# A change to a kernel

A Trainium2 kernel in Tile. Each change is traced through the code before it is run; then its result is given, and at the end why.

## The inputs

From the reference program:

~~~python
D_MODEL = 1024
BATCH = 1
SEQ = 256
DEPTH = 2
HEAD_DIM = 64
A_HEADS = 8
A_KV_HEADS = 2
A_GROUP = A_HEADS // A_KV_HEADS
A_WINDOW = 128
A_BLOCK = 128
A_BAND_BLOCKS = 3
B_HEADS = 8
GRID_W = 64
B_MAX_ROWS = 8
B_WIN_C = 16
B_QBLOCK_C = 16
B_KBAND_C = 32
FFN_HIDDEN = -(-8 * D_MODEL // (3 * 256)) * 256
ROPE_THETA = 10000.0
EPS = 1e-6
NEG = -1e30
A_Q_W = A_HEADS * HEAD_DIM
A_KV_W = A_KV_HEADS * HEAD_DIM
B_W = B_HEADS * HEAD_DIM
IN_WIDTHS = [A_Q_W, A_KV_W, A_KV_W, B_W, B_W, B_W, D_MODEL, D_MODEL]
IN_COLS = sum(IN_WIDTHS)
IN_SPLITS = np.cumsum(IN_WIDTHS)[:-1].tolist()
N_HEADS_A = 8
HEAD_DIM_A = 64
D_A = N_HEADS_A * HEAD_DIM_A
ATTN_PATTERNS = ((128, 1), (512, 4), (2048, 16))
ATTN_BLOCK = 128
NUM_BUCKETS = 32
MAX_DISTANCE = 2048
N_HEADS_M = 4
HEAD_DIM_M = 128
D_M = N_HEADS_M * HEAD_DIM_M
CONV_K = 4
MLSTM_CHUNK = 128
P_IN = 3 * D_A + 2 * D_M
D_FF = 2816
N_EXPERTS = 8
TOP_K = 2
D_FF_E = 3584
N_DENSE = (DEPTH + 1) // 2
N_MOE = DEPTH // 2
def setup_inputs(seed=0):
    out = dict(first_inputs(seed))
    for name, value in second_inputs(seed + 1).items():
        if name != "x":
            out[name + "_2"] = value
    return out
def setup_inputs(seed=0):
    import zlib
    import numpy as np
    out = dict(_drawn_inputs(seed))
    spreads = {}
    factors = {'attn_norm_g': 7.415,
     'q_norm_a': 8.0,
     'k_norm_a': 8.0,
     'sink_a': 8.0,
     'q_norm_b': 8.0,
     'k_norm_b': 8.0,
     'rel_bias_b': 2.836,
     'rel_bias_2': 3.507,
     'b_gate_2': 8.0,
     'conv_b_2': 8.0,
     'm_norm_g_2': 25.453,
     'router_b_2': 8.0}
    for name, (base, spread) in spreads.items():
        noise = np.random.default_rng([zlib.crc32(name.encode()), seed]).standard_normal(out[name].shape)
        drawn = base * np.exp(spread * noise) if base else spread * noise
        out[name] = __import__('jax').numpy.asarray(drawn.astype(out[name].dtype))
    for name, factor in factors.items():
        out[name] = (out[name] * factor).astype(out[name].dtype)
    return out
~~~

## The kernel

This version passes the check below. Parts that the changes do not touch are left out, as marked.

~~~python
import contextlib
import math
import numpy as np
import concourse.bass as bass
import concourse.tile as tile
from concourse import mybir
# ... lines 7 to 12 stand in the diff
S, D, NL, FF, FE, NE = 256, 1024, 2, 2816, 3584, 8
NEG = -1e30
ALPHA = (2.0 * NL) ** 0.25
TWO_PI = 2.0 * math.pi
MAGIC = 12582912.0
_BUFS = {
    "raw": 4, "wh": 5, "wl": 5, "s2": 24, "bc": 2, "tiny": 40, "mm": 4, "ax": 4,
# ... lines 20 to 26 stand in the diff
_BESIDE = 1
_POOL = 2
_EVERY = 10
_EXTRA = ["0", "1", "2", "s2"]
_LEAD = 4
_GROUPS = 1
_COLS = {}
def _constants():
    p = np.arange(128)
    cols = {}
    cols["ident"] = np.eye(128)
    cols["inv"] = np.tile((10000.0 ** (-np.arange(32, dtype=np.float64) / 32))[None, :], (128, 1))
    key = np.arange(S)[None, :]
    far = np.where(np.abs(key[:, :128] + 128 - p[:, None]) <= 128, 0.0, NEG)
    cols["mask"] = np.concatenate([far.T, np.zeros((128, 128)), far], axis=1)
    low = p[None, :] <= p[:, None]
    cols["cmask"] = np.where(low, 0.0, NEG)
    cols["cmaskT"] = np.where(low.T, 0.0, NEG)
    cols["upper"] = (p[:, None] <= p[None, :]).astype(float)
    cols["supper"] = (p[:, None] < p[None, :]).astype(float)
    cols["ones"] = np.ones((128, 128))
    cols["iota"] = np.tile(p[None, :] + 1.0, (128, 1))
    cols["fold"] = (p[:, None] % 8 == np.arange(8)[None, :]).astype(float)
    cols["rev8"] = np.tile((8.0 - np.arange(8))[None, :], (128, 1))
    at = 0
# ... lines 52 to 80 left out
class Weights:
    def __init__(self):
        self.pieces, self.parts = [], []
        self.size = {}
    def add(self, blocks, w, e):
        name = "wpre" if e is None else "wexp"
        per, sub = 2048 // w, 1024 // w
        for i in range(0, len(blocks), per):
            part = blocks[i : i + per]
            n = len(part)
            key = (name, e)
            at = self.size.get(key, 0)
            self.size[key] = at + 128 * n * w
            for j in range(0, n, sub):
                self.parts.append((len(self.pieces), j, min(sub, n - j)))
            self.pieces.append((name, e, at, n, w, part))
class Stream:
    def __init__(self, k, order, e=None):
        self.k, self.order, self.e = k, order, e
        self.used = self.split = self.loaded = self.over = 0
        self.raw, self.ready = {}, {}
        self.to_pool = 0
        self.done, self.held, self.lead = -1, True, _AHEAD
        self.slots, last, used = [], {}, {}
        ring, many = ["raw"] * _BUFS["raw"], {"raw": _BUFS["raw"], "s2": _GROUPS}
        wide = e is None
        for i, piece in enumerate(order.pieces):
            if wide and piece[0] == "wexp":
                ring, wide = _EXTRA + ring + ["bc"], False
            if i == len(order.pieces) - 12:
                ring = [a for a in ring if a != "bc"]
            a = ring.pop(0)
            ring.append(a)
            used[a] = used.get(a, -1) + 1
            slot = a, used[a] % many.get(a, 1)
            self.slots.append((a, last.get(slot, -1)))
            last[slot] = i
    def room(self, a, n, w):
        k = self.k
        if a == "raw":
            return [k.tl(k.ring, "raw", [128, n, w])], n
        if a == "bc":
            return [k.row(1024).rearrange("p (n w) -> p n w", w=w) for _ in range(2)], 1024 // w
        if a == "s2":
            return [k.s2(1, 512) for _ in range(n)], 1
        at = 2048 * int(a)
        return [k.wide[:, at : at + n * w].rearrange("p (n w) -> p n w", w=w)], n
    def load(self, upto):
        k = self.k
        while self.loaded < len(self.order.pieces) and (self.loaded < upto or self.slots[self.loaded][1] <= self.done):
            if self.held and self.slots[self.loaded][0] == "bc":
                return
            name, e, at, n, w, _ = self.order.pieces[self.loaded]
            size = 128 * n * w
            a = self.slots[self.loaded][0]
            if name == "wpre":
                src = k.io[name][at : at + size].rearrange("(p n c) -> p n c", p=128, n=n)
            else:
                e = self.e if e < 0 else e
                src = k.io[name][bass.ds(e, 1), at : at + size].rearrange("o (p n c) -> (o p) n c", p=128, n=n)
            tiles, per = self.room(a, n, w)
            for i, raw in enumerate(tiles):
                k.nc.sync.dma_start(raw, src[:, per * i : per * i + per])
            self.raw[self.loaded] = tiles, per
            self.loaded += 1
    def ahead(self, upto):
        k = self.k
        nc = k.nc
        parts = self.order.parts
        while self.split < min(upto, len(parts)):
            p, j, m = parts[self.split]
            e = self.order.pieces[p][1]
            self.load(p + 1)
            (tiles, per), w = self.raw[p], self.order.pieces[p][4]
            wh = k.tl(k.ring, "wh", [128, m, w], F32R)
            wl = k.tl(k.ring, "wl", [128, m, w], F32R)
# ... lines 157 to 159 left out
            for i in range(0, m, step):
                h, l = wh[:, i : i + step], wl[:, i : i + step]
                raw = tiles[(j + i) // per][:, (j + i) % per : (j + i) % per + step]
                nc.scalar.copy(h, raw)
                engine.tensor_tensor(l, raw, h.bitcast(F32), op=ALU.subtract)
            self.ready[self.split] = [(wh[:, i], wl[:, i]) for i in range(m)]
            self.split += 1
            if self.split == len(parts) or parts[self.split][0] != p:
# ... lines 168 to 177 left out
class Transposed:
    def __init__(self, k, make):
        self.k, self.make = k, make
        self.tiles = None
        self.gens, self.r, self.rh = {}, [None, None], [None, None]
    def parts(self):
        if self.tiles is None:
            k = self.k
            self.tiles = [k.tl(k.keep, tag, [128, 8, S], F32R) for tag in ("xTh", "xTl")]
        return self.tiles
    def feed(self, t, n):
        self.gens[t, n] = None
        self.gens[t, n] = self.k.go(self.make(t, n, self))
    def cut(self, t, n, src):
        hi, lo = (a[:, 4 * n : 4 * n + 4, 128 * t : 128 * t + 128] for a in self.parts())
        self.k.split_T(lambda i: src[:, 128 * i : 128 * i + 128], 4, hi, lo)
    def all(self):
        self.k.finish(*self.gens.values())
    def __call__(self, t, k):
        self.k.finish(self.gens[t, k // 4])
        hi, lo = self.parts()
        return hi[:, k, 128 * t : 128 * t + 128], lo[:, k, 128 * t : 128 * t + 128]
class Kernel:
    def __init__(self, tc, io, upto="all", orders=None):
        self.tc, self.nc, self.io = tc, tc.nc, io
# ... lines 203 to 205 left out
        self.order = self.orders[0]
        self.stream = None if self.dry else Stream(self, self.order)
        self.uid = 0
        self.ev = 0
        self.side = []
    def tl(self, pool, tag, shape, dt=F32):
        self.uid += 1
        if self.dry:
            return _Nothing()
        return pool.tile(list(shape), dt, tag=tag, name=f"{tag}_{self.uid}", bufs=_BUFS.get(tag, 1))
    def s2(self, *shape, dt=F32):
        return self.tl(self.work, "s2", [128, *shape], dt)
    def row(self, *shape):
        return self.tl(self.work, "bc", [128, *shape])
    def tiny(self, *shape):
        return self.tl(self.small, "tiny", [128, *shape])
    def ax(self, *shape):
        return self.tl(self.psum, "ax", [128, *shape])
    def mm(self, *shape):
        return self.tl(self.psum, "mm", [128, *shape])
    def c(self, name):
        a, b = _COLS[name]
        return self.cst[:, a:b]
    def bcast_row(self, dst, src, queue=None):
        (queue or self.nc.gpsimd).dma_start(dst, src.partition_broadcast(128))
    def go(self, gen):
        self.side.append(gen)
        self.step(gen)
        return gen
    def step(self, gen):
        try:
            next(gen)
        except StopIteration:
            self.side.remove(gen)
    def tick(self):
        for g in list(self.side):
            if g in self.side:
                self.step(g)
    def wait(self, name):
        for _ in range(_WAIT[name]):
            yield
    def until(self, *gens):
        while any(g in self.side for g in gens):
            yield
    def finish(self, *gens):
        for g in gens:
            while g in self.side:
                self.tick()
    def begin(self, blocks, w=512, e=None):
        if self.dry:
            self.order.add(blocks, w, e)
    def parts(self, n, w=512):
        sub = 1024 // w
        for j in range(0, n, sub):
            m = min(sub, n - j)
            yield j, ([(_Nothing(), _Nothing())] * m if self.dry else self.stream.next())
# ... lines 262 to 264 left out
    def mac(self, out, x, w, first, last):
        nc = self.nc
        (xh, xl), (wh, wl) = x, w
        nc.tensor.matmul(out, xh, wh, start=first, stop=False)
        nc.tensor.matmul(out, xh, wl, start=False, stop=False)
        nc.tensor.matmul(out, xl, wh, start=False, stop=last)
    def project(self, lhs, nk, cols, done, k0=0, w=512, outer=0):
# ... lines 272 to 274 left out
        def part(t, j, blocks):
            if out[t] is None:
                out[t] = self.mm(w)
            for i, b in enumerate(blocks):
# ... lines 279 to 285 left out
        gen = self.parts(nk, w)
        for _ in range(inner):
            j, blocks = next(gen)
# ... lines 289 to 291 left out
        rest = list(gen)
# ... lines 293 to 297 left out
    def project_T(self, xT, arr, l, c0, done):
        nc = self.nc
        self.begin([(128 * k, [(arr, (l,), c0, 512)]) for k in range(8)])
        out = [self.mm(2, S) for _ in range(2)]
        xT.all()
        hi, lo = xT.parts()
        for j, blocks in self.parts(8):
            for c in range(4):
                o = out[c // 2][:, c % 2]
                z = slice(128 * c, 128 * c + 128)
                for i, (wh, wl) in enumerate(blocks):
                    k = j + i
                    kw = dict(skip_group_check=True)
# ... lines 311 to 318 left out
    def evac(self, dst, src):
        nc = self.nc
        self.ev += 1
        if self.ev % 2:
            nc.scalar.copy(dst, src)
        else:
            nc.vector.tensor_copy(dst, src)
    def rstd(self, ss, shape, scale, eps):
        nc = self.nc
        r = self.tiny(*shape)
# ... lines 329 to 332 left out
    def split_T(self, src, n, hi, lo, scale=None):
        nc = self.nc
        ps = self.ax(n, 128)
        for i in range(n):
            nc.tensor.transpose(ps[:, i], src(i), self.c("ident"))
        if scale is None:
            nc.scalar.copy(hi, ps)
            nc.vector.tensor_tensor(lo, ps, hi.bitcast(F32), op=ALU.subtract)
        else:
            nc.scalar.activation(hi, ps, AF.Copy, scale=scale)
            nc.vector.scalar_tensor_tensor(lo, ps, scale, hi.bitcast(F32), op0=ALU.mult, op1=ALU.subtract)
    def to_T(self, src, n, dst):
        nc = self.nc
        ps = self.ax(n, 128)
        for i in range(n):
            nc.tensor.transpose(ps[:, i], src(i), self.c("ident"))
        self.evac(dst, ps)
    def plain(self, t, n, xT):
        z = slice(512 * n, 512 * n + 512)
        yield
        xT.cut(t, n, self.x[t][:, z])
    def scaled(self, g):
        ss = [self.tiny(2) for _ in range(2)]
        def f(t, n, xT):
            nc = self.nc
# ... lines 358 to 364 stand in the diff
                r = self.tl(self.small, "rms", [128, 2])
                nc.gpsimd.tensor_tensor(s[:, 0:1], s[:, 0:1], s[:, 1:2], op=ALU.add)
                nc.gpsimd.tensor_scalar(s[:, 0:1], s[:, 0:1], 1.0 / D, 1e-6, op0=ALU.mult, op1=ALU.add)
                nc.gpsimd.tensor_tensor(r[:, 0:1], s[:, 0:1], self.mhalf, op=ALU.pow)
                nc.gpsimd.tensor_scalar(r[:, 1:2], r[:, 0:1], 0.5, None, op0=ALU.mult)
                xT.r[t], xT.rh[t] = r[:, 0:1], r[:, 1:2]
            yield from self.wait("x")
            xT.cut(t, n, xg)
        return f
    def normed(self, g, b, routed=False):
        st = [self.tiny(2, 6) for _ in range(2)]
        def f(t, n, xT):
# ... lines 377 to 379 left out
            V.bn_stats(st[t][:, n], x[:, 512 * n : 512 * n + 512])
# ... lines 381 to 384 left out
            mv = self.tiny(2)
            V.bn_aggr(mv, st[t])
            r = self.rstd(mv[:, 1:2], (1,), 1.0, 1e-5)
            if t == 0 and not self.dry:
                self.stream.to_pool = _POOL
            Z = [slice(512 * i, 512 * i + 512) for i in range(2)]
            for z in Z:
                V.scalar_tensor_tensor(x[:, z], x[:, z], mv[:, 0:1], g[:, z], op0=ALU.subtract, op1=ALU.mult)
            for z in Z:
                V.scalar_tensor_tensor(x[:, z], x[:, z], r, b[:, z], op0=ALU.mult, op1=ALU.add)
            for i in range(2):
# ... lines 396 to 405 stand in the diff
            yield
    def rope_tables(self):
        nc = self.nc
        pos = self.tiny(2)
        V = nc.gpsimd
        V.tensor_copy(pos, self.pos)
        ang, n, nh, nl, t0 = [self.s2(2, 32) for _ in range(5)]
        def less(a, v):
            V.tensor_scalar(t0, a, v, None, op0=ALU.mult)
            V.tensor_tensor(ang, ang, t0, op=ALU.subtract)
# ... lines 416 to 418 left out
        V.tensor_scalar(n, n, MAGIC, None, op0=ALU.subtract)
        V.tensor_scalar(nh, n, 1.0 / 4096, MAGIC, op0=ALU.mult, op1=ALU.add)
        V.tensor_scalar(nh, nh, MAGIC, 4096.0, op0=ALU.subtract, op1=ALU.mult)
        V.tensor_tensor(nl, n, nh, op=ALU.subtract)
        rest, parts = TWO_PI, []
        for _ in range(4):
            m, e = math.frexp(rest)
            v = math.ldexp(round(math.ldexp(m, 11)), e - 11)
            parts.append(v)
            rest -= v
        for v in parts[:3]:
            for part in (nh, nl):
                less(part, v)
        less(n, parts[3])
        V.tensor_scalar(n, ang, 1.0 / TWO_PI, MAGIC, op0=ALU.mult, op1=ALU.add)
        V.tensor_scalar(n, n, MAGIC, None, op0=ALU.subtract)
        for v in parts:
            less(n, v)
        for _ in range(5):
            yield
        nc.vector.tensor_scalar(ang, ang, 3.1415925, -3.1415925, op0=ALU.min, op1=ALU.max)
        cos = self.tl(self.small, "cos", [128, 2, 32])
        sin = self.tl(self.small, "sin", [128, 2, 32])
        nsin = self.tl(self.small, "nsin", [128, 2, 32])
# ... lines 443 to 449 left out
    def rope_gains(self, g, scale):
        V = self.nc.vector
        gc = self.tl(self.small, "ropeg", [128, 2, 64])
        gs = self.tl(self.small, "ropeg", [128, 2, 64])
        for half in range(2):
            a = slice(32 * half, 32 * half + 32)
            b = slice(32 - 32 * half, 64 - 32 * half)
# ... lines 457 to 461 left out
    def head_norm(self, ps, nh, scale):
# ... lines 463 to 465 left out
        ss = self.tiny(nh)
# ... lines 467 to 476 left out
        V = self.nc.vector
# ... lines 478 to 486 left out
        V.tensor_tensor(out, qn, sw, op=ALU.add)
    def softmax_pair(self, t, h0, q, k, v, bias, nk, sink, o):
        nc = self.nc
        V = nc.vector
        nt = nk // 128
        ps = self.ax(2, nk)
# ... lines 493 to 496 left out
        yield from self.wait("s0")
        mx, nm, den = self.tiny(2), self.tiny(2), self.tiny(2)
# ... lines 499 to 506 left out
        yield from self.wait("s1")
        for i in range(2):
            nc.scalar.activation(P[:, i], P[:, i], AF.Exp, bias=nm[:, i : i + 1], accum_out=den[:, i : i + 1])
        if sink is not None:
            es = self.tiny(2)
            V.tensor_tensor(es, sink[:, h0 : h0 + 3 : 2], mx, op=ALU.subtract)
# ... lines 513 to 515 left out
        yield from self.wait("s2")
        pt = ps.rearrange("p a (b c) -> p (a b) c", c=128)
        PT = P.rearrange("p a (b c) -> p (a b) c", c=128)
        for i in range(2 * nt):
            nc.tensor.transpose(pt[:, i], PT[:, i], self.c("ident"))
        self.evac(PT, pt)
        yield from self.wait("s3")
# ... lines 523 to 527 left out
    def attention(self, deps, q, k, v, bias, nk, sink, y, beside=None):
        yield from self.until(*deps())
        yield from self.wait("a")
        jobs = [(t, h0) for t in range(2) for h0 in (0, 1, 4, 5)]
        live = []
        o, left = {}, {0: 4, 1: 4}
        while jobs or live:
            for item in list(live):
                t, gen = item
                try:
                    next(gen)
                except StopIteration:
                    live.remove(item)
                    left[t] -= 1
                    if left[t] == 0:
                        self.go(self.heads_out(o[t], y, t))
            if jobs and len(live) < (_BESIDE if beside in self.side else _PAIRS):
# ... lines 545 to 547 left out
                gen = self.softmax_pair(t, h0, q, k, v, bias, nk(t), sink, o[t])
# ... lines 549 to 553 left out
    def heads_out(self, o, y, t):
        y[t] = None
        yield from self.wait("o")
# ... lines 557 to 560 left out
    def ffn(self, xT, gate_up, down, first, nxt):
# ... lines 562 to 567 left out
        for seg in (6, 5):
            uT = {}
            def hidden(j, t, ps):
# ... lines 571 to 577 left out
                yield from self.wait("u")
# ... lines 579 to 592 left out
            last = done + seg == nj
# ... lines 594 to 604 left out
    def branches(self, G, which, l):
        V = self.nc.vector
        for br, (wait, y, arr, side) in enumerate(which):
            def lhs(t, k):
                self.finish(wait)
# ... lines 610 to 619 left out
    def mix(self, G, t, n):
        yield from self.wait("mix")
# ... lines 622 to 632 left out
    def first_block(self, l, xT, nxt, heads):
        nc = self.nc
        V = nc.vector
        io = self.io
# ... lines 637 to 644 left out
        G = [self.tl(self.keep, f"gate{t}", [128, 2 * D]) for t in range(2)]
# ... lines 646 to 650 left out
        def prep_q(t, ps):
# ... lines 652 to 659 left out
            yield from self.wait("q")
# ... lines 661 to 664 left out
        def prep_k(t, ps):
# ... lines 666 to 671 left out
            yield from self.wait("k")
# ... lines 673 to 679 left out
        self.project(xT, 8, W(1792, 512), keep_v, outer=4)
        self.project(xT, 8, W(0, 512), later(prep_q))
        self.project(xT, 8, W(512, 256), later(prep_k), w=256)
# ... lines 683 to 692 left out
        def prep_b(dst, gain):
            def f(t, ps):
                qn = yield from self.head_norm(ps, 8, xT.r[t])
                V.tensor_tensor(qn, qn, gain[:, None].to_broadcast([128, 8, 64]), op=ALU.mult)
                yield from self.wait("b")
# ... lines 698 to 719 left out
        xT = Transposed(self, self.scaled(g))
# ... lines 721 to 729 left out
        V = nc.vector
        e, z, q, p = [self.tiny(*shape) for _ in range(4)]
        V.tensor_scalar(e, f, -1.0, None, op0=ALU.mult)
        V.tensor_tensor(e, e, f, op=ALU.min)
        nc.scalar.activation(e, e, AF.Exp)
        yield
        V.tensor_scalar(z, e, 2.0, None, op0=ALU.add)
        V.reciprocal(z, z)
        V.tensor_tensor(z, z, e, op=ALU.mult)
        V.tensor_tensor(q, z, z, op=ALU.mult)
# ... lines 740 to 745 left out
        V.tensor_tensor(p, p, z, op=ALU.mult)
        V.tensor_scalar(e, f, 0.0, None, op0=ALU.min)
        V.tensor_tensor(e, e, p, op=ALU.subtract)
        yield
        return e
    def conv(self, ps, taps, h, xx, wait):
        nc = self.nc
        V = nc.vector
# ... lines 754 to 761 left out
        V.scalar_tensor_tensor(a, th, 1.0, a, op0=ALU.add, op1=ALU.mult)
        xx[h] = d
    def mlstm(self, l, deps, xx, thz, mg, bif, wif, out):
        nc = self.nc
        V, T = nc.vector, nc.tensor
        sc = 128.0 ** -0.5
        wm = []
        for i in range(3):
            w = self.s2(4, 128)
            nc.gpsimd.dma_start(w, self.io["w_m"][l, :, 4 * i : 4 * i + 4])
            wm.append(w)
        yield from self.until(*deps)
        yield from self.wait("m0")
        xms, xcs = [xx[h][:, 0] for h in range(4)], [xx[h][:, 1] for h in range(4)]
        qk, vT = [], []
        for h in range(4):
            ps = self.ax(2, S)
            T.matmul(ps[:, 0], wm[0][:, h], xcs[h], start=True, stop=True)
            T.matmul(ps[:, 1], wm[1][:, h], xcs[h], start=True, stop=True)
            d = self.s2(2, S)
            nc.scalar.activation(d, ps, AF.Copy, scale=0.5)
            qk.append(d)
            yield from self.wait("m1")
        for h0 in range(0, 4, 2):
            ps, d = self.ax(2, S), self.s2(2, S)
            for h in range(2):
                T.matmul(ps[:, h], wm[2][:, h0 + h], xms[h0 + h], start=True, stop=True)
            nc.scalar.copy(d, ps)
            vT += [d[:, 0], d[:, 1]]
            yield from self.wait("m2")
        psg = self.ax(2, 8)
        for t in range(2):
            z = slice(128 * t, 128 * t + 128)
            for i in range(12):
                src = (qk[i % 4][:, 0], qk[i % 4][:, 1], vT[i % 4])[i // 4]
                T.matmul(psg[:, t], src[:, z], wif[:, i], start=i == 0, stop=i == 11)
        gi, gf = self.tiny(2, 4), self.tiny(2, 4)
        V.tensor_tensor(gi, psg[:, :, 0:4], bif[:, None, 0:4].to_broadcast([128, 2, 4]), op=ALU.add)
        V.tensor_tensor(gf, psg[:, :, 4:8], bif[:, None, 4:8].to_broadcast([128, 2, 4]), op=ALU.add)
        yield from self.wait("m3")
        vv = self.wide[:, 3072:5136].rearrange("p (n h d) -> p n h d", n=4, h=4)
        vx = []
        for t in range(2):
            ps = self.ax(4, 128)
            for h in range(4):
                T.matmul(ps[:, h], xms[h][:, 128 * t : 128 + 128 * t], wm[2][:, h], start=True, stop=True)
            d = vv[:, t]
            nc.gpsimd.memset(d[:, :, 128:129], 1.0)
            nc.scalar.copy(d[:, :, 0:128], ps)
            vx.append(d)
            yield from self.wait("m4")
        ps = self.ax(4, 128)
        for h in range(4):
            T.matmul(ps[:, h], xcs[h][:, 0:128], wm[1][:, h], start=True, stop=True)
        kt = self.s2(4, 128)
        nc.scalar.activation(kt, ps, AF.Copy, scale=0.5 * sc)
        lf = yield from self.log_sigmoid(gf, (2, 4))
        ps = self.ax(3, 4)
        for t in range(2):
            T.matmul(ps[:, t], self.c("upper"), lf[:, t], start=True, stop=True)
        T.matmul(ps[:, 2], self.c("ones"), lf[:, 0], start=True, stop=True)
        b, r, mp = self.tiny(3, 4), self.tiny(2, 4), self.tiny(2, 4)
        V.tensor_copy(b, ps)
        V.tensor_tensor(r, gi, b[:, 0:2], op=ALU.subtract)
        nc.gpsimd.memset(mp[:, 0], 0.0)
        yield from self.wait("m5")
        C = None
        for t in range(2):
            z = slice(128 * t, 128 * t + 128)
            mx = self.tiny(4)
            A, W = self.s2(4, 128), self.s2(4, 128)
            ps = self.ax(4, 128)
            for h in range(4):
                T.transpose(ps[:, h], r[:, t, h : h + 1].to_broadcast([128, 128]), self.c("ident"))
# ... lines 836 to 840 left out
            yield from self.wait("m6")
            pss = self.ax(4, 128)
            for h in range(4):
                T.matmul(pss[:, h], qk[h][:, 1, z], qk[h][:, 0, z], start=True, stop=True)
            yield from self.wait("m7")
            for h in range(4):
                T.transpose(ps[:, h], mx[:, h : h + 1].to_broadcast([128, 128]), self.c("ident"))
            V.tensor_tensor(A, self.c("cmaskT")[:, None].to_broadcast([128, 4, 128]), ps, op=ALU.subtract)
# ... lines 849 to 852 left out
            em = self.tiny(4)
            V.tensor_tensor(em, b[:, t], mx, op=ALU.add)
            nc.scalar.activation(em, em, AF.Exp, scale=-1.0)
            if t:
                iw = self.tiny(4)
                V.tensor_tensor(iw, mp[:, 1], mx, op=ALU.subtract)
                nc.scalar.activation(iw, iw, AF.Exp)
            yield from self.wait("m8")
            V.scalar_tensor_tensor(W, pss, sc, A, op0=ALU.mult, op1=ALU.mult)
            yield from self.wait("m9")
            num = vv[:, 2]
            for h0 in range(0, 4, 2):
                ps = self.ax(2, 129)
                for h in range(2):
                    T.matmul(ps[:, h], W[:, h0 + h], vx[t][:, h0 + h], start=True, stop=True)
                nc.scalar.copy(num[:, h0 : h0 + 2], ps)
            yield from self.wait("m10")
            if t == 0:
                V.tensor_tensor(kt, kt, A[:, :, 127:128].to_broadcast([128, 4, 128]), op=ALU.mult)
                yield from self.wait("m11")
                C = vv[:, 3]
                for h0 in range(0, 4, 2):
                    ps = self.ax(2, 129)
                    for h in range(2):
                        T.matmul(ps[:, h], kt[:, h0 + h], vx[0][:, h0 + h], start=True, stop=True)
                    nc.scalar.copy(C[:, h0 : h0 + 2], ps)
            else:
                for h0 in range(0, 4, 2):
                    ps = self.ax(2, 129)
                    for h in range(2):
                        T.matmul(ps[:, h], qk[h0 + h][:, 0, z], C[:, h0 + h], start=True, stop=True)
                    for h in range(2):
                        V.scalar_tensor_tensor(num[:, h0 + h], ps[:, h], iw[:, h0 + h : h0 + h + 1], num[:, h0 + h], op0=ALU.mult, op1=ALU.add)
                    yield from self.wait("m12")
            den = self.tiny(4)
# ... lines 888 to 892 left out
            mv, st = self.tiny(4, 2), self.tl(self.small, "stats", [128, 4, 6])
            V.tensor_tensor(y, num[:, :, 0:128], den[:, :, None].to_broadcast([128, 4, 128]), op=ALU.mult)
            for h in range(4):
                V.bn_stats(st[:, h], y[:, h])
                V.bn_aggr(mv[:, h], st[:, h])
            rs = self.rstd(mv[:, :, 1], (4,), 1.0, 1e-5)
            yield from self.wait("m13")
            for h in range(4):
                V.tensor_scalar(y[:, h], y[:, h], mv[:, h, 0:1], rs[:, h : h + 1], op0=ALU.subtract, op1=ALU.mult)
            f = y.rearrange("p h d -> p (h d)")
            V.tensor_tensor(f, f, mg, op=ALU.mult)
            V.scalar_tensor_tensor(f, thz[t], 1.0, f, op0=ALU.add, op1=ALU.mult)
            yield from self.wait("m14")
            hi, lo = self.s2(4, 128, dt=F32R), self.s2(4, 128, dt=F32R)
            self.split_T(lambda i: y[:, i], 4, hi, lo, scale=0.5)
            out[t] = hi, lo
    def ln_rows(self, l, i):
        g, b = self.row(D), self.row(D)
# ... lines 911 to 916 stand in the diff
        x = self.x
        taps = self.tl(self.small, "taps", [128, 4, 5])
        nc.gpsimd.dma_start(taps, io["taps"][l])
        wif = self.tl(self.small, "wif", [128, 12, 8])
        nc.gpsimd.dma_start(wif, io["w_if"][l])
        bif = self.tl(self.small, "bif", [128, 8])
        self.bcast_row(bif, io["b_if"][l])
        mg = self.wide[:, 5136:5648]
        self.bcast_row(mg, io["m_g"][l])
        if l == 0:
            self.bias2 = self.wide[:, 0:3072].rearrange("p (a b) -> p a b", a=8)
            nc.gpsimd.dma_start(self.bias2, io["bias_d"])
            lc = self.s2(384)
            nc.gpsimd.dma_start(lc, io["lc"])
            nc.gpsimd.tensor_tensor(self.bias2, self.bias2, lc[:, None].to_broadcast([128, 8, 384]), op=ALU.add)
        bias = self.bias2
        G = [self.tl(self.keep, f"gate{t}", [128, 2 * D]) for t in range(2)]
        xx, thz, convs = {}, {}, []
        def conv(c, ps):
            for i in range(2):
                convs.append(self.go(self.conv(ps[:, i], taps[:, c + i], c + i, xx, None)))
# ... lines 938 to 943 left out
        M = self.go(self.mlstm(l, convs, xx, thz, mg, bif, wif, ym))
        qT, kT, va = {}, {}, {}
        def keep(dst, scale):
            def f(c, ps):
                d = self.s2(2, S)
                nc.scalar.activation(d, ps, AF.Copy, scale=scale)
                dst[c // 2] = d
            return f
        def keep_v(t, ps):
            va[t] = self.s2(512)
            self.evac(va[t], ps)
        self.project_T(xT, "w_in_2", l, 0, keep(qT, 0.125))
        self.project_T(xT, "w_in_2", l, 512, keep(kT, 1.0))
        self.project(xT, 8, [("w_in_2", (l,), 1024, 512)], keep_v)
        half = lambda h: slice(64 * (h % 2), 64 * (h % 2) + 64)
        pair = lambda h: (h // 4, h // 2 % 2)
        A = self.go(self.attention(
# ... lines 961 to 966 left out
        for n in range(2):
            bg = self.row(D)
            self.bcast_row(bg, io["b_gate"][l, n])
            for j in range(2):
                def gate(t, ps):
                    g = G[t][:, D * n + 512 * j : D * n + 512 * j + 512]
                    V.tensor_tensor(g, ps, bg[:, 512 * j : 512 * j + 512], op=ALU.add)
                    nc.scalar.activation(g, g, AF.Tanh, scale=0.5)
                self.project(xT, 8, [("w_gate_2", (l,), D * n + 512 * j, 512)], gate)
# ... lines 976 to 979 left out
        g, b = self.ln_rows(l, 0)
        xT = Transposed(self, self.normed(g, b, l % 2 == 1))
# ... lines 982 to 987 left out
        if l % 2 == 0:
            g, b = self.ln_rows(l, 1)
            nxt = Transposed(self, self.normed(g, b))
            self.ffn(xT, (("ffn_w13_2", (l // 2,), 0), ("ffn_w13_2", (l // 2,), FF)), ("ffn_w2_2", (l // 2,)), ALPHA, nxt)
            return nxt
        if self.upto == "pre":
            xT.all()
# ... lines 995 to 1019 stand in the diff
        rw = self.s2(8, 8)
        nc.gpsimd.dma_start(rw, io["router_w"])
        rs = self.tl(self.small, "r_w", [128, 8, 16], F32R)
        nc.scalar.copy(rs[:, :, 0:8], rw)
        V.tensor_tensor(rs[:, :, 8:16], rw, rs[:, :, 0:8].bitcast(F32), op=ALU.subtract)
# ... lines 1025 to 1049 stand in the diff
        bc = [128, 2, 8]
        rev = self.c("rev8")[:, None].to_broadcast(bc)
        def top(L):
            v, at, oh = self.tiny(2), self.tiny(2), self.tiny(2, 8)
            V.reduce_max(v, L, axis=AX.X)
            V.tensor_tensor(oh, L, v[:, :, None].to_broadcast(bc), op=ALU.is_equal)
            V.tensor_tensor(oh, oh, rev, op=ALU.mult)
# ... lines 1057 to 1073 stand in the diff
        def rest():
            for _ in range(8):
                yield
            e, w = self.tiny(2), self.tiny(2)
            V.tensor_tensor(e, v2, v1, op=ALU.subtract)
            nc.scalar.activation(e, e, AF.Exp)
            V.tensor_scalar(w, e, 1.0, None, op0=ALU.add)
            V.reciprocal(w, w)
            V.tensor_tensor(e, e, w, op=ALU.mult)
            V.tensor_tensor(o1, o1, w[:, :, None].to_broadcast(bc), op=ALU.mult)
# ... lines 1084 to 1091 stand in the diff
        for t in range(2):
            nc.gpsimd.tensor_scalar(self.x[t], self.x[t], ALPHA, None, op0=ALU.mult)
        return rest()
    def gather(self, key, side, got):
        nc = self.nc
        V, T = nc.vector, nc.tensor
        oh = self.s2(4, 128, dt=F32R)
        for t in range(2):
            V.tensor_scalar(oh[:, t], self.c("iota"), key[:, t], None, op0=ALU.is_equal)
        yield
        rows = []
        for n in range(2):
            ps = self.ax(512)
            z = slice(512 * n, 512 * n + 512)
            i = 0
            for t in range(2):
                for src in (self.xh, self.xl):
                    T.matmul(ps, oh[:, t], src[:, t, z], start=i == 0, stop=i == 3)
                    i += 1
# ... lines 1111 to 1127 stand in the diff
        self.finish(gen)
        oh, xh, xl = (_Nothing(),) * 3 if self.dry else parts
        hT, gens = {}, {}
        def hidden(j, ps):
            u = self.s2(2, 256)
            nc.scalar.activation(u[:, 0], ps[:, 0:256], AF.Silu)
            V.tensor_tensor(u[:, 1], ps[:, 256:512], u[:, 0], op=ALU.mult)
            yield from self.wait("h")
# ... lines 1136 to 1138 left out
        def scatter(n, ps):
            yh, yl = self.s2(512, dt=F32R), self.s2(512, dt=F32R)
            nc.scalar.copy(yh, ps)
            V.tensor_tensor(yl, ps, yh.bitcast(F32), op=ALU.subtract)
            yield from self.wait("y")
            for t in range(2):
                ps = self.ax(512)
                T.matmul(ps, oh[:, 2 + t], yh, start=True, stop=False)
# ... lines 1147 to 1152 stand in the diff
        for j in range(nj):
            if j == nj - 3:
                nxt = between()
            self.begin([(128 * k, [("exp_w13_2", (0,), 256 * j, 256), ("exp_w13_2", (0,), FE + 256 * j, 256)]) for k in range(8)], e=e)
            ps = self.mm(512)
            for k0, blocks in self.parts(8):
                for i, b in enumerate(blocks):
                    k = k0 + i
                    self.mac(ps, (xh[:, k], xl[:, k]), b, k == 0, k == 7)
                if k == 7:
                    gens[j] = self.go(hidden(j, ps))
# ... lines 1164 to 1166 left out
        for n in range(2):
            self.begin([(128 * k, [("exp_w2_2", (0,), 512 * n, 512)]) for k in range(nk)], e=e)
            ps = self.mm(512)
            for k0, blocks in self.parts(nk):
                for i, b in enumerate(blocks):
                    k = k0 + i
                    self.finish(gens[k // 2])
                    d = hT[k // 2]
                    self.mac(ps, (d[:, k % 2], d[:, 2 + k % 2]), b, k == 0, k == nk - 1)
                if k == nk - 1:
                    last = self.go(scatter(n, ps))
                self.tick()
                self.used()
        return nxt, last
    def moe(self, xT, l):
        nc, tc = self.nc, self.tc
        V = nc.vector
        xT.all()
        rest = self.route()
        col = lambda a, e: a[:, :, e : e + 1]
        def gather(e):
            got = []
            return self.go(self.gather(col(self.key, e), e % 2, got)), got
        got = gather(0)
        self.go(rest)
        if not self.dry:
            self.stream.held, self.stream.lead = False, _BUFS["wh"]
# ... lines 1194 to 1216 stand in the diff
        self.order = self.orders[1]
        self.stream = None if self.dry else Stream(self, self.order, e)
        yield
        self.order, self.stream = before
    def run(self):
        nc, tc, io = self.nc, self.tc, self.io
        with tc.tile_pool(name="keep", bufs=1) as self.keep, tc.tile_pool(name="ring", bufs=1) as self.ring, \
             tc.tile_pool(name="work", bufs=1) as self.work, tc.tile_pool(name="small", bufs=1) as self.small, \
             tc.tile_pool(name="psum", bufs=4, space=bass.MemoryType.PSUM) as self.psum, tc.manual_schedule():
            self.pos = self.tl(self.small, "posi", [128, 2], I32)
            nc.gpsimd.dma_start(self.pos, io["pos"])
            heads = self.heads_g(0)
            self.x = [self.tl(self.keep, f"x{t}", [128, D]) for t in range(2)]
            self.wide = self.tl(self.work, "wide", [128, 6144])
            self.cst = self.tl(self.keep, "cst", [128, _CST.shape[1]])
            g = self.row(D)
            nc.sync.dma_start(self.x[0], io["x"][0:128])
            nc.sync.dma_start(self.cst[:, 0:160], io["cst"][:, 0:160])
            self.bcast_row(g, io["attn_g"][0], nc.sync)
            nc.sync.dma_start(self.x[1], io["x"][128:256])
            if not self.dry:
                self.stream.load(2)
            nc.sync.dma_start(self.cst[:, 160:], io["cst"][:, 160:])
            if not self.dry:
                self.stream.load(_BUFS["raw"])
            self.mhalf = self.tl(self.small, "mhalf", [128, 1])
# ... lines 1243 to 1248 left out
            self.tables = self.go(self.rope_tables())
            for l in range(NL):
                if l:
                    heads = self.heads_g(l)
                if l + 1 < NL:
                    g = self.row(D)
                    self.bcast_row(g, io["attn_g"][l + 1])
# ... lines 1256 to 1260 left out
                if self.upto == f"a{l}":
                    xT.all()
                    for t in range(2):
                        nc.sync.dma_start(io["out"][128 * t : 128 * t + 128], self.x[t])
# ... lines 1265 to 1267 left out
            self.finish(*self.side)
def _bias_b(rb):
# ... lines 1270 to 1277 left out
    n = rb.shape[2] * rb.shape[3]
    at = np.where(valid, dr * rb.shape[3] + np.clip(dc, 0, 30), n)
    flat = np.concatenate([rb.reshape(2, 8, n), np.full((2, 8, 1), NEG, np.float32)], axis=2)
    got = flat[:, :, at]
    return np.ascontiguousarray(got.transpose(0, 2, 1, 3, 4)).reshape(2, 128, 8 * 6 * 64)
def _bias_d(rb):
# ... lines 1284 to 1288 left out
    return rb[bucket].transpose(0, 2, 1)
def _small(inp):
    a = {}
    a["x"] = inp["x"].reshape(S, D)
    a["pos"] = inp["positions"].reshape(2, 128).T
# ... lines 1294 to 1306 left out
    a["b_gate"] = inp["b_gate_2"].reshape(2, 2, D)
    a["ln_g"], a["ln_b"] = inp["ln_g_2"], inp["ln_b_2"]
# ... lines 1309 to 1313 left out
def _pack(out, order, inp, name, e):
    for n, at_e, at, nb, w, part in order.pieces:
        if (n, at_e) != (name, e):
            continue
        rows = []
        for k0, cols in part:
            rows.append(np.concatenate([inp[r[0]][r[1]][k0 : k0 + 128, r[2] : r[2] + r[3]] for r in cols], axis=1))
        block = np.concatenate(rows, axis=1)
        out[at : at + block.size] = block.reshape(-1)
def build(inp, upto="all"):
# ... lines 1324 to 1326 left out
    io = {k: nc.dram_tensor(f"in_{k}", v.shape, mybir.dt.from_np(v.dtype), kind="ExternalInput").ap() for k, v in arrays.items()}
    sizes = {"wpre": (sum(int(np.prod(inp[k].shape)) for k in _PRE),), "wexp": (NE, 3 * D * FE)}
    for k, shape in sizes.items():
        io[k] = nc.dram_tensor(f"in_{k}", shape, F32, kind="ExternalInput").ap()
    io["out"] = nc.dram_tensor("out_0_dram", (S, D), F32, kind="ExternalOutput").ap()
    dry = Kernel(_Nothing(), {k: _Nothing() for k in io}, upto)
    dry.run()
    with tile.TileContext(nc) as tc:
        Kernel(tc, io, upto, dry.orders).run()
# ... lines 1336 to 1338 left out
    for e in range(NE):
        _pack(arrays["wexp"][e], dry.orders[0], {n: inp[n][:, e] for n in ("exp_w13_2", "exp_w2_2")}, "wexp", 0)
    return nc, {f"in_{k}": v for k, v in arrays.items()}
def kernel(**inputs):
# ... lines 1343 to 1345 left out
    return r.results[0]["out_0_dram"].reshape(1, S, D)
~~~

## The check

Each version is built for the chip and then run in the instruction-level simulator with its race detector on. The run must end, and the outputs must be finite and agree with the reference within bounds. A version can fail by a data race, a semaphore race, a deadlock, NaN or inf, wrong values, a read of memory that it has not written, or a refusal by the build. The simulator fills memory that was never written with NaN and refuses most reads of bytes that still belong to an earlier tile. Tile gives a tile its slot at its first write; tiles of one tag take their slots in the order in which the code first writes them, while other ready work may be reordered; a deadlock over slots is found when the kernel is built.

## Change 1, to the kernel above

~~~diff
--- before.py
+++ after.py
@@ -7,6 +7,7 @@
 F32 = mybir.dt.float32
 F32R = mybir.dt.float32r
 I32 = mybir.dt.int32
+BF16 = mybir.dt.bfloat16
 AF = mybir.ActivationFunctionType
 ALU = mybir.AluOpType
 AX = mybir.AxisListType
@@ -20,7 +21,7 @@
     "gqb": 2, "hg": 2, "ropeg": 4, "taps": 2, "wif": 2, "bif": 2, "stats": 2, "rms": 4,
 }
 _AHEAD = 3
-_WAIT = {"g": 2, "h": 3, "y": 2, "a": 0, "q": 4, "k": 3, "b": 2, "s0": 1, "s1": 1, "s2": 2, "s3": 2, "o": 1, "mix": 3, "u": 3, "x": 2, "n0": 2, "n1": 1}
+_WAIT = {"r": 6, "g": 2, "h": 3, "y": 2, "a": 0, "q": 4, "k": 3, "b": 2, "s0": 1, "s1": 1, "s2": 2, "s3": 2, "o": 1, "mix": 3, "u": 3, "x": 2, "n0": 2, "n1": 1}
 _WAIT.update({f"m{i}": 1 for i in range(15)})
 _WAIT.update({"q": 5, "s3": 3, "n0": 3, "m0": 0, "m2": 2})
 _PAIRS = 3
@@ -358,7 +359,7 @@
             z = slice(512 * n, 512 * n + 512)
             xg = self.s2(512)
             nc.vector.tensor_tensor(xg, self.x[t][:, z], g[:, z], op=ALU.mult)
-            junk = self.wide[:, 5648:5904].bitcast(mybir.dt.bfloat16)
+            junk = self.wide[:, 5648:5904].bitcast(BF16)
             nc.scalar.activation(junk, self.x[t][:, z], AF.Square, accum_out=ss[t][:, n : n + 1])
             if n:
                 s = ss[t]
@@ -396,10 +397,9 @@
                 yield from self.wait("n1" if i else "n0")
                 xT.cut(t, i, x[:, Z[i]])
             if routed:
-                self.routed(t, xT)
+                self.split_x(t)
                 if t:
-                    for t in range(2):
-                        self.split_x(t)
+                    self.routed(xT)
         return f
     def until_set(self, d, key):
         while key not in d:
@@ -911,6 +911,21 @@
         self.bcast_row(g, self.io["ln_g"][l, i])
         self.bcast_row(b, self.io["ln_b"][l, i])
         return g, b
+    def last_rows(self, l):
+        nc = self.nc
+        rows = []
+        for src in (self.io["ln_g"][l, 1], self.io["ln_b"][l, 1]):
+            for n in range(2):
+                r = self.s2(512)[0:1]
+                nc.gpsimd.dma_start(r, src[512 * n : 512 * n + 512].rearrange("(o c) -> o c", o=1))
+                rows.append(r)
+        yield from self.wait("r")
+        self.rows = [self.row(D) for _ in range(2)]
+        for i in range(4):
+            ps = self.ax(512)
+            nc.tensor.matmul(ps, self.c("ones")[0:1], rows[i], start=True, stop=True)
+            self.evac(self.rows[i // 2][:, 512 * (i % 2) : 512 * (i % 2) + 512], ps)
+            yield
     def second_block(self, l, xT):
         nc, io = self.nc, self.io
         V = nc.vector
@@ -995,25 +1010,23 @@
             for t in range(2):
                 nc.sync.dma_start(io["out"][128 * t : 128 * t + 128], x[t])
             return
-        self.last_norm(*self.moe(xT, l))
-    def last_norm(self, g, b):
+        self.moe(xT, l)
+    def last_norm(self, st, g, b):
         nc = self.nc
         V = nc.vector
-        st, mv, r, m = [], [], [], []
+        mv, r = [], []
         for t in range(2):
-            st.append(self.tiny(2, 6))
             mv.append(self.tiny(2))
-            for n in range(2):
-                V.bn_stats(st[t][:, n], self.x[t][:, 512 * n : 512 * n + 512])
             V.bn_aggr(mv[t], st[t])
             r.append(self.rstd(mv[t][:, 1:2], (1,), 1.0, 1e-5))
+        Z = [slice(512 * n, 512 * n + 512) for n in range(2)]
         for t in range(2):
-            for n in range(2):
-                z = slice(512 * n, 512 * n + 512)
-                x = self.x[t][:, z]
-                V.scalar_tensor_tensor(x, x, mv[t][:, 0:1], g[:, z], op0=ALU.subtract, op1=ALU.mult)
-                V.scalar_tensor_tensor(x, x, r[t], b[:, z], op0=ALU.mult, op1=ALU.add)
-            nc.sync.dma_start(self.io["out"][128 * t : 128 * t + 128], self.x[t])
+            x = self.x[t]
+            for z in Z:
+                V.scalar_tensor_tensor(x[:, z], x[:, z], mv[t][:, 0:1], g[:, z], op0=ALU.subtract, op1=ALU.mult)
+            for z in Z:
+                V.scalar_tensor_tensor(x[:, z], x[:, z], r[t], b[:, z], op0=ALU.mult, op1=ALU.add)
+                nc.sync.dma_start(self.io["out"][128 * t : 128 * t + 128, z], x[:, z])
     def load_router(self):
         nc, io = self.nc, self.io
         V = nc.vector
@@ -1025,25 +1038,30 @@
         rb = self.tl(self.small, "r_b", [16, 1])
         nc.gpsimd.dma_start(rb, io["router_b"])
         self.router = rs, rb
-        self.logits = self.ax(2, 8)
-    def routed(self, t, xT):
+        self.counts = self.tl(self.small, "r_c", [128, 256], BF16)
+        nc.gpsimd.tensor_copy(self.counts[:, 0:128], self.c("supper"))
+        nc.gpsimd.tensor_copy(self.counts[:, 128:256], self.c("ones"))
+    def routed(self, xT):
         nc = self.nc
         T = nc.tensor
         rs, rb = self.router
-        ps = self.ax(128)
-        for k in range(8):
-            for i, a in enumerate(xT.parts()):
-                T.matmul(ps[0:16], rs[:, k], a[:, k, 128 * t : 128 * t + 128], start=k == i == 0, stop=k == 7 and i == 1)
-        both = self.s2(128)[0:16]
-        nc.vector.tensor_scalar(both, ps[0:16], rb, None, op0=ALU.add)
-        T.matmul(self.logits[:, t], both, self.c("fold")[0:16], start=t == 0, stop=True, skip_group_check=True)
+        ps = self.ax(2, 128)[0:16]
+        for i, a in enumerate(xT.parts()):
+            for t in range(2):
+                for k in range(8):
+                    T.matmul(ps[:, t], rs[:, k], a[:, k, 128 * t : 128 * t + 128], start=i == t == k == 0, stop=i == 1 and k == 7, skip_group_check=True)
+        both = self.s2(2, 128)[0:16]
+        nc.vector.tensor_scalar(both, ps, rb, None, op0=ALU.add)
+        self.logits = self.ax(2, 8)
+        for t in range(2):
+            T.matmul(self.logits[:, t], both[:, t], self.c("fold")[0:16], start=t == 0, stop=True, skip_group_check=True)
+    def split_x(self, t):
+        nc = self.nc
         if t == 0:
             self.xh = self.tl(self.keep, "gate0", [128, 2, D], F32R)
             self.xl = self.tl(self.keep, "gate1", [128, 2, D], F32R)
-    def split_x(self, t):
-        nc = self.nc
         nc.scalar.copy(self.xh[:, t], self.x[t])
-        nc.vector.tensor_tensor(self.xl[:, t], self.x[t], self.xh[:, t].bitcast(F32), op=ALU.subtract)
+        nc.gpsimd.tensor_tensor(self.xl[:, t], self.x[t], self.xh[:, t].bitcast(F32), op=ALU.subtract)
     def route(self):
         nc = self.nc
         V, T = nc.vector, nc.tensor
@@ -1057,17 +1075,18 @@
             V.reduce_max(at, oh, axis=AX.X)
             V.tensor_tensor(oh, oh, at[:, :, None].to_broadcast(bc), op=ALU.is_equal)
             return v, oh
-        keep = lambda n: self.tl(self.small, n, [128, 2, 8])
-        gate, sel, key = keep("r_gate"), keep("r_sel"), keep("r_key")
+        keep = lambda n, dt=F32: self.tl(self.small, n, [128, 2, 8], dt)
+        gate, sel, key = keep("r_gate"), keep("r_sel", BF16), keep("r_key")
         L = self.tiny(2, 8)
         v1, o1 = top(self.logits)
         V.scalar_tensor_tensor(L, o1, -3e38, self.logits, op0=ALU.mult, op1=ALU.add)
         v2, o2 = top(L)
         V.tensor_tensor(sel, o1, o2, op=ALU.add)
         ps = self.ax(3, 8)
-        T.matmul(ps[:, 0], self.c("supper"), sel[:, 0], start=True, stop=True)
-        T.matmul(ps[:, 1], self.c("ones"), sel[:, 0], start=True, stop=False)
-        T.matmul(ps[:, 1], self.c("supper"), sel[:, 1], start=False, stop=True)
+        before, ones = self.counts[:, 0:128], self.counts[:, 128:256]
+        T.matmul(ps[:, 0], before, sel[:, 0], start=True, stop=True)
+        T.matmul(ps[:, 1], ones, sel[:, 0], start=True, stop=False)
+        T.matmul(ps[:, 1], before, sel[:, 1], start=False, stop=True)
         V.scalar_tensor_tensor(key, ps[:, 0:2], 1.0, sel, op0=ALU.add, op1=ALU.mult)
         self.gate, self.key = gate, key
         self.most = self.tl(self.small, "r_most", [128, 1], I32)
@@ -1084,8 +1103,8 @@
             V.tensor_tensor(o2, o2, e[:, :, None].to_broadcast(bc), op=ALU.mult)
             V.tensor_tensor(gate, o1, o2, op=ALU.add)
             ps = self.ax(8)
-            T.matmul(ps, self.c("ones"), sel[:, 0], start=True, stop=False)
-            T.matmul(ps, self.c("ones"), sel[:, 1], start=False, stop=True)
+            T.matmul(ps, ones, sel[:, 0], start=True, stop=False)
+            T.matmul(ps, ones, sel[:, 1], start=False, stop=True)
             most = self.tiny(1)
             V.reduce_max(most, ps, axis=AX.X)
             V.tensor_copy(self.most, most)
@@ -1111,17 +1130,17 @@
             rows.append(self.s2(512))
             self.evac(rows[n], ps)
             yield
-        ps = self.ax(2, 128)
-        for t in range(2):
-            T.transpose(ps[:, t], oh[:, t].bitcast(F32), self.c("ident"))
-        nc.scalar.copy(oh[:, 2:4], ps)
         both = self.tl(self.keep, ("xTh", "xTl")[side], [128, 2, 8, 128], F32R)
         for n in range(2):
             yield from self.wait("g")
             z = slice(4 * n, 4 * n + 4)
             self.split_T(lambda i: rows[n][:, 128 * i : 128 * i + 128], 4, both[:, 0, z], both[:, 1, z])
+        ps = self.ax(2, 128)
+        for t in range(2):
+            T.transpose(ps[:, t], oh[:, t].bitcast(F32), self.c("ident"))
+        nc.scalar.copy(oh[:, 2:4], ps)
         got += [oh, both[:, 0], both[:, 1]]
-    def expert(self, e, got, gate, between):
+    def expert(self, e, got, gate, between, added):
         nc = self.nc
         V, T = nc.vector, nc.tensor
         gen, parts = got
@@ -1147,6 +1166,7 @@
                 T.matmul(ps, oh[:, 2 + t], yl, start=False, stop=True)
                 xs = self.x[t][:, 512 * n : 512 * n + 512]
                 V.scalar_tensor_tensor(xs, ps, gate[:, t], xs, op0=ALU.mult, op1=ALU.add)
+                added(t, n)
                 yield
         nj = FE // 256
         nxt = None
@@ -1194,23 +1214,31 @@
             self.stream.load(0)
             self.stream.ahead(self.stream.used + self.stream.lead)
             self.stream.lead = _LEAD
+        st = [self.tl(self.small, f"r_st{t}", [128, 2, 6]) for t in range(2)]
         for e in range(NE):
-            got, last = self.expert(e, got, col(self.gate, e), lambda: gather(e + 1) if e + 1 < NE else None)
-        rows = self.ln_rows(l, 1)
-        self.finish(last)
+            end = e + 1 == NE
+            got, last = self.expert(
+                e, got, col(self.gate, e),
+                lambda: self.go(self.last_rows(l)) if end else gather(e + 1),
+                lambda t, n: V.bn_stats(st[t][:, n], self.x[t][:, 512 * n : 512 * n + 512]) if end else None,
+            )
+        self.finish(*self.side)
         n = nc.values_load(self.most[0:1, 0:1], min_val=0, max_val=S)
         with tc.If(n > 128):
             V.tensor_scalar(self.key, self.key, -128.0, None, op0=ALU.add)
             with tc.For_i(0, NE) as e, self.again(e):
                 got = []
                 gen = self.go(self.gather(col(self.key, 0), 0, got))
-                _, last = self.expert(-1, (gen, got), col(self.gate, 0), lambda: None)
+                _, last = self.expert(-1, (gen, got), col(self.gate, 0), lambda: None, lambda t, n: None)
                 self.finish(last)
                 for a in (self.key, self.gate):
                     spare = self.tiny(2, 8)
                     V.tensor_copy(spare, a)
                     V.tensor_copy(a[:, :, 0:7], spare[:, :, 1:8])
-        return rows
+            for t in range(2):
+                for n in range(2):
+                    V.bn_stats(st[t][:, n], self.x[t][:, 512 * n : 512 * n + 512])
+        self.last_norm(st, *self.rows)
     @contextlib.contextmanager
     def again(self, e):
         before = self.order, self.stream
~~~

### Trace

1. The diff, hunk by hunk.
 - `BF16` is named; `_WAIT["r"] = 6` is added; `junk` only changes its spelling.
 - `normed`: `split_x(t)` runs per t, and `routed(xT)` once at t=1.
 - `last_rows`: four `s2` row loads, two `bc` tiles, four `ax` tiles, K=1 matmuls and `evac`.
 - `last_norm` takes `st` and stores 512-column halves.
 - `load_router`: `r_c` is [128,256] BF16.
 - `routed`: one `ax(2,128)` for both t; `logits` is allocated later.
 - `split_x` allocates `gate0`/`gate1`, and `xl` moves to gpsimd.
 - `route`: `sel` is BF16, and the counts matmuls use `r_c`.
 - `gather`: the transpose of `oh` moves to the end. `expert` gains `added`.
 - `moe`: `r_st0/1`, `last_rows` as `between` for e=7, `finish(*self.side)`, and statistics repeated in the `If`.

2. `routed`: could t=1 lose its sum? The only start is i=t=k=0. It clears the bank's bits on the quadrant of partitions 0-15. The write at t=1, k=0 finds clear bits on columns 128-255 and overwrites; k=1..7 and the i=1 pass (k=0..7) add. No later start touches the bank. The Trainium skill's PSUM page gives exactly this idiom for disjoint columns. In `logits`, t=0 starts and t=1 writes other columns. Sound.

3. BF16 counts: `r_c` is filled from `supper` and `ones` on gpsimd, SBUF to SBUF, before `routed`. `sel` holds 0 or 1, and o1 and o2 are disjoint, so BF16 is exact. Both matmul operands are BF16 and the sums (at most 256) are in fp32 PSUM. `key` reads one PSUM input (`ps`) and one SBUF input. Legal and exact.

4. `split_x` at t=0 writes `xl[:,0]` in the slot of `gate1`, which earlier waited until t=1. Are readers of G[1] issued later? The `mix` calls and the start of `normed` are in left-out lines. Between the start of the t=0 norm and this write stand the `n0` (3) and `n1` (1) ticks. The printed lines do not settle it. The gpsimd operands are all SBUF.

5. `added`: the lambda reads `end` when called. A scatter of e=6 that is still live once e=7 has begun sees `end` True and runs an extra `bn_stats`. e=7's scatter for the same (t,n) later rewrites `st[t][:,n]` in full after its own add to x. In the `If`, all four are recomputed after the loop. Values hold.

6. `gather`: `oh[:,2:4]` is written before `got +=`, and `expert` first runs `self.finish(gen)`. The order closes it.

7. `last_rows`: lhsT is `ones[0:1]`, [1,128]; rhs is [1,512] on partition 0; the output is 512 fp32, one bank. Each `s2` row is written on its one partition and only that is read. Operands are legal.

8. The `bc` slots: does anything else own them when `last_rows` writes? `Stream` puts `bc` in its ring. At the first `wexp` piece the ring becomes 0, 1, 2, s2, four raw, bc: nine entries. Counting wexp pieces from 0, bc falls on 8, 17, and so on, i = 8 mod 9. One expert: 14 values of j, 8 blocks, 4 per piece, gives 28 pieces; w2 gives 2 x 28/4 = 14; 42 in all. Eight experts give 336. The removal comes at 336-12 = 324. Piece 323 = 9*35+8 is bc, the last one. Both bc slots go to it, since `room` makes two rows.

9. Where is 323? Expert 7 begins at 294, so 323 is its local piece 29: the second piece of w2, n=0, local parts 58 and 59 (two parts per piece). Its slot predecessor is 314, local 20, the first piece of j=10. `load` fetches 323 once 314 is done, which is by the start of j=11.

10. When does `last_rows` reach `self.row`? `between()` runs at j == 14-3 = 11. `go` steps it to the first of six yields. Ticks 1 to 5 spend the rest, and tick 6 allocates the rows and writes row 0. The w2 loop ticks once per part. The tail of the w13 loop is left out; its shape matches the w2 loop, so a tick per part is likely but not printed. At four ticks per j, tick 6 falls in j=12, second part, local part 49. Ticks 7, 8 and 9 write the other halves, up to j=13's first part (52).

11. Has piece 323 been split by then? `ahead` runs `lead` = `_LEAD` = 4 parts past use, and `wh` has 5 slots, so splitting stands near part 54. Parts 58 and 59 are unread. Their readers, `nc.scalar.copy(h, raw)` and the subtraction, come later in the code than the `evac` into the new bc rows.

12. What follows? Row 0's first write needs a bc slot held by piece 323. That slot frees only after scalar copies issued behind it. `evac` alternates scalar and vector, so within two calls one sits on the scalar queue. ScalarE and VectorE queues are strict FIFO by the Trainium skill's PSUM page, and the body is under `tc.manual_schedule()`. The copy of part 58 stands behind the evac, and the evac waits for that copy: a cycle.

13. Could 323 instead be loaded after the rows? Then its DMA would need a slot that the rows hold until `last_norm`, which follows all the stream's matmuls; that is also a cycle. Only two escapes are left: a tick rate in the left-out lines slow enough that part 59 is split first, or a scheduler that moves the later splits ahead of the blocked evac. With such reordering, four `ax` tiles could wait while w13 and w2 matmuls, which use `mm`, go on; so this escape is real if the manual schedule allows it.

14. Before the change, `ln_rows(l, 1)` stood after expert 7's loop, behind every split of bc pieces. The removal at 324 guarded that position, not a write in j=12. Space grows by little: `r_c` is 512 bytes, and `r_st` and the rows are small or share tags.

15. Weighing: routing, counts, statistics and gather hold. The bc rows are taken about five parts before the last bc piece is read. That points to a slot cycle found at build, with doubt from the unseen tick line and from reordering.

Verdict before the run: it deadlocks (chance of passing: 36 in 100).

### Result

The version deadlocked.

~~~text
DeadlockException: Deadlock detected!
Tile bc_4447_20284 (needed by I-20288, InstTensorCopy from kernel.py::324) is waiting for a slot of tag 'bc' of pool 'work' (bufs=2); all of that tag's slots are held by bc_4399_20097, bc_4400_20098.
Tile raw_4457_20312 (needed by I-20313, InstDMACopy from kernel.py::144) is waiting for a slot of tag 'raw' of pool 'ring' (bufs=4); all of that tag's slots are held by raw_4385_20043, raw_4392_20071, raw_4439_20250, raw_4446_20276.
Tile ax_4463_20337 (needed by I-20338, InstMatmult from kernel.py::926) is waiting for a slot of tag 'ax' of pool 'psum' (bufs=4); all of that tag's slots are held by ax_4449_20286, ax_4451_20290, ax_4454_20305, ax_4459_20323.
If the tiles on a line above must be live at the same time, raise bufs= for their tag or give some of them another tag.
  line 1372, in kernel: nc, arrays = build({k: np.asarray(v) for k, v in inputs.items()})
  line 1362, in build: with tile.TileContext(nc) as tc:
~~~

## Trying a fix

Steps 8 to 12 found it: `bc_4399` and `bc_4400` are the two rows of piece 323, and `bc_4447`, awaited by `InstTensorCopy` I-20288, is the first of `last_rows`. The `ax` and `raw` lines are its followers. The ring must drop `bc` before piece 323.

~~~diff
--- before.py
+++ after.py
@@ -109,5 +109,5 @@
             if wide and piece[0] == "wexp":
                 ring, wide = _EXTRA + ring + ["bc"], False
-            if i == len(order.pieces) - 12:
+            if i == len(order.pieces) - 20:
                 ring = [a for a in ring if a != "bc"]
             a = ring.pop(0)
~~~

Twenty pieces are those of expert 7 from j=11 on, 6 of w13 and 14 of w2. The last `bc` piece becomes 314, of j=10, split before `between()` runs. Piece 323 moves to slot "0" behind piece 315, and the next `s2` piece, 326, still follows 318. The new risk is in pressure on the 24 `s2` slots, or in a value or race fault that the deadlock hid; both look smaller than the cure. Chance of passing: 83 in 100.

The patched version passed the check.

The check passed, so the `bc` cycle is gone and no fault behind it showed; the patched version was not run on a chip. The patch cures the fault. It keeps the early rows and gives up lending `bc` to piece 323. "The ring must drop `bc` before piece 323" is too strong: taking the rows later would also break the cycle. The "14 of w2" and the tick rate rest on left-out lines.

## Why change 1 failed

Tiles of one tag take slots in code order, and a slot returns only after its tile's last use, so where no other slot of the tag can come free, a tile may not wait for a slot whose remaining uses stand behind its own first write on an engine that is held to the written order, as here by `tc.manual_schedule()`. The text of the check, the code and the message give this rule. Before the change, `ln_rows(l, 1)` stood after expert 7's loop, behind every split of a `bc` piece.

On a chip. The build stops while the instructions are being ordered, so no program exists and nothing reaches a chip.

The trace in hindsight. The verdict was right, and steps 8 to 12 decided it.

Step 10 rested on a left-out line ("likely but not printed"), and the message fits its rate. Step 9 leaned on an unprinted `nk` of 28, consistent with `hT[k // 2]` and 14 values of j.

Step 13 left reordering open. The result closes that escape here. Line 324 of the failing version is `nc.scalar.copy(dst, src)` in `evac`, so the first evac of step 12 already sat on the scalar queue. Step 4's doubt about `gate1` is not settled by the failing build; the patched version keeps those lines and passed.

To carry over. When a change moves the first write of tiles earlier and their tag is also lent to a stream's ring, compute the last stream piece on that tag and the part at which it is split, and compare it with the tick of the new first write.
